# Two-layer trunk with HGRN heads, attention heads and squared-ReLU MLP

A Trainium2 kernel in Tile, and a series of changes to it. Each change is traced through the code, then its result is given.

The kernel records every operation as an `Op` with read and write lists of `Buf` and `Part` objects, and `prog.order()` turns the record into one order in which the instructions are emitted. Each of the two layers projects normalised activations into HGRN and attention heads, adds their output to the residual, and runs an MLP whose up and down products are formed from seven block products each. The matrix operands of the projections and the MLP are split into a high and a low F32R part, so TensorE sums three products into a PSUM bank for each such operand pair. VectorE and ScalarE empty the banks, and DMAs from the SP queue move weights, spills and results. Attention keys pass through the DRAM buffers `qk_st[1, u]`, which `Head.k` loads back, and each tile takes a place in its tag's `COUNT` slots at its first write.

## The inputs

The reference program's inputs, by name, type and shape:

~~~text
x: float32 [1, 1024, 1024]
norm_mix: float32 [2, 1024]
w_in: float32 [2, 1024, 3584]
attn_out_gain: float32 [2, 512]
hgrn_lb_logits: float32 [2, 512]
hgrn_out_gain: float32 [2, 128]
w_out: float32 [2, 1024, 1024]
norm_mlp: float32 [2, 1024]
w_up: float32 [2, 1024, 4096]
w_down: float32 [2, 4096, 1024]
norm_final: float32 [1024]
~~~

## The kernel

This version passes the check below. Parts that the changes do not touch are left out, as marked.

~~~python
import heapq
import itertools
from contextlib import ExitStack
import numpy as np
import concourse.bass as bass
import concourse.tile as tile
from concourse import mybir
from concourse._compat import with_exitstack
F32 = mybir.dt.float32
F32R = mybir.dt.float32r
U32 = mybir.dt.uint32
AF = mybir.ActivationFunctionType
OP = mybir.AluOpType
D = 1024
S = 1024
L = 2
AH = 8
HH = 4
EPS = 1e-6
NEG = -1e30
KT = D // 128
NH = 2
W = 512
Q = 256
G_IN, G_OUT, G_UP, G_DN = 14, 4, 16, 16
G_LAYER = G_IN + G_OUT + G_UP + G_DN
SIDE = (0, 1)
LEVELS = (1, 2, 4, 8, 16, 32, 64)
MASKED = 5
EARLY = 10
COUNT = {"kk": 4, "slot": 69, "raw": 4, "trig": 2, "whi": 8, "wlo": 8, "ls": 4, "last": 2, "row": 2, "rc": 4, "z": 2, "gemm": 3, "sc": 2, "tr": 2, "acc": 1,
         "dram": 1 << 20, "const": 1 << 20}
LOOKAHEAD = {"PE": 60e3, "SP": 36e3}
PATIENCE = 5e3
RELEASE = {"PE": 200.0, "ACT": 190.0, "DVE": 190.0, "SP": 900.0}
TABLES = {"ln": "natural_log_exp_and_others", "sig": "sigmoid_and_others"}
def weave(*parts):
    live = [[0, *p] if isinstance(p, tuple) else [0, p, 1] for p in parts]
    while live:
        part = min(live, key=lambda p: p[0] / p[2])
        part[0] += 1
        if next(part[1], live) is live:
            live.remove(part)
class Buf:
    def __init__(self, name, tag, shape, dt, width=None):
        self.name, self.tag, self.shape, self.dt, self.width = name, tag, shape, dt, width
        self.tile, self.writers, self.readers, self.left = None, [], [], 0
        self.first, self.last, self.taken = None, None, False
    def __getitem__(self, key):
        return self.tile[key]
    @property
    def t(self):
        return self.tile if self.width is None else self.tile[:, :self.width]
class Part:
    def __init__(self, buf, start, stop):
        self.buf, self.start, self.stop = buf, start, stop
        self.writers, self.readers = [], []
    @classmethod
    def of(cls, buf, start, stop):
        part = cls(buf, start, stop)
        part.writers, part.readers = list(buf.writers), list(buf.readers)
        return part
    @property
    def t(self):
        return self.buf.tile[:, self.start:self.stop]
    def __getitem__(self, key):
        return self.t[key]
class Op:
    def __init__(self, index, engines, writes, reads, emit, table, join):
        self.index, self.engines, self.emit, self.table = index, engines, emit, table
        base = [getattr(b, "buf", b) for b in writes + reads]
        self.bufs = list(dict.fromkeys(base))
        self.preds, self.succs, self.writes, self.fresh = set(), [], list(dict.fromkeys(base[:len(writes)])), []
        self.ready, self.start, self.on = 0.0, None, None
        for b in reads:
            self.preds.update(b.writers)
            b.readers.append(self)
        for b in self.writes:
            if b.first is None:
                b.first = index
        for b in writes:
            self.preds.update(b.readers)
            if join:
                b.writers = b.writers + [self]
            else:
                self.preds.update(b.writers)
                b.writers, b.readers = [self], []
        self.preds.discard(self)
        for b in self.bufs:
            b.left += 1
            b.last = index
        for p in self.preds:
            p.succs.append(self)
        self.waiting = len(self.preds)
class Program:
    LATENCY = {"PE": 210.0, "ACT": 190.0, "DVE": 190.0, "SP": 1800.0}
    TABLE = 1280.0
    def __init__(self):
        self.ops = []
    def op(self, eng, cost, writes, reads, emit, table=None, join=False):
        engines = eng if isinstance(eng, dict) else {eng: cost}
        self.ops.append(Op(len(self.ops), engines, list(writes), list(reads), emit, table, join))
    def order(self):
# ... lines 104 to 127 left out
        for o in self.ops:
            if not o.waiting:
                arrive(o)
        now, done, out = 0.0, 0, []
        while done < len(self.ops):
# ... lines 133 to 192 left out
            if kind == "end":
# ... lines 194 to 199 left out
                for s in o.succs:
                    lag = 0.0 if s.engines.keys() == {o.on} and o.on != "SP" else self.LATENCY[o.on]
                    s.ready = max(s.ready, now + lag)
                    s.waiting -= 1
                    if not s.waiting:
                        seq += 1
                        heapq.heappush(events, (max(now, s.ready), seq, "ready", s))
# ... lines 207 to 214 left out
def trunk(ctx: ExitStack, tc: tile.TileContext, xT, wts, cols, trig, toep, lmask, ident_d, out):
    nc = tc.nc
    V, A, PE = nc.vector, nc.scalar, nc.tensor
    ctx.enter_context(tc.manual_schedule())
    const = ctx.enter_context(tc.tile_pool(name="const", bufs=1))
    sbuf = ctx.enter_context(tc.tile_pool(name="sbuf", bufs=1))
    psum = ctx.enter_context(tc.tile_pool(name="psum", bufs=1, space=bass.MemoryType.PSUM))
    dram = ctx.enter_context(tc.tile_pool(name="dram", bufs=1, space=bass.MemoryType.DRAM))
    pools = {t: sbuf for t in COUNT}
    pools.update({t: psum for t in ("gemm", "sc", "tr", "acc")}, dram=dram, const=const)
    C_MIX, C_MLP, C_FIN, C_ATT, C_HG, C_LB = 0, 16, 32, 40, 48, 50
# ... lines 226 to 240 left out
    def col(i):
        return colt[:, i:i + 1]
    def slot(name, dt=F32, shape=None, width=None):
        return Buf(name, "slot", shape or [128, W], dt, width)
    def bank(name, tag, width=None):
        return Buf(name, tag, [128, W], F32, width)
    def c_mm(n):
        return max(107.0, 2.3 + n / 2.4)
    def c_act(n):
        return 80.0 + 0.833 * n
    def c_tt(n):
        return 65.0 + 1.042 * n
    def c_ts(n):
        return 65.0 + 0.521 * n
    def tt(dst, a, b, kind, n=W, extra=()):
        op("DVE", c_tt(n), [dst[0]], [x[0] for x in (a, b) if x[0] is not None] + list(extra),
           lambda e: V.tensor_tensor(dst[1](), a[1](), b[1](), op=kind))
    def whole(b):
        return b, lambda: b.t
    def act(dst, src, func, n=W, bias=None, scale=1.0, table=None):
        op("ACT", c_act(n), [dst], [src] + ([bias] if bias else []),
           lambda e: A.activation(dst.t, src.t, func, bias=bias.t if bias else 0.0, scale=scale), table)
# ... lines 263 to 271 left out
    def hilo(src, name, pair=False):
# ... lines 273 to 278 left out
        return hi, lo
    def load(dst, view, src, nbytes, src_buf=None, join=False):
        op("SP", max(650.0, nbytes / 360.0), [dst], [src_buf] if src_buf else [], lambda e: nc.sync.dma_start(view(), src()), join=join)
    class Group:
        def __init__(self, g, name):
            self.g, self.name, self.pieces, self.halves = g, name, {}, {}
        def raw(self, i):
            h, j = divmod(i, 2)
            if h not in self.halves:
                raw = self.halves[h] = Buf(self.name, "raw", [128, 1024], F32)
                load(raw, lambda: raw.t, lambda: wts[self.g][:, h * 1024:(h + 1) * 1024], 1 << 19)
            raw = self.halves[h]
            return raw, lambda: raw[:, j * 512:(j + 1) * 512]
# ... lines 292 to 295 left out
    def parts(src, name):
        hi, lo = Buf(name + "h", "whi", [128, 512], F32R), Buf(name + "l", "wlo", [128, 512], F32R)
        split(whole(hi), whole(lo), src, 512)
        return hi, lo
    def gemm(ps, pieces, xs, ts=slice(0, W)):
        n = len(xs)
        for k0 in range(0, n, 2):
            (wh, wl), xx = pieces[k0 // 4], xs[k0:k0 + 2]
            def emit(e, k0=k0, wh=wh, wl=wl, xx=xx):
                for j in range(2):
                    k = k0 + j
                    cs = slice(k % 4 * 128, k % 4 * 128 + 128)
                    xh, xl = xx[j]
                    PE.matmul(ps.t, lhsT=wh[:, cs], rhs=xh[:, ts], start=k == 0, stop=False)
                    PE.matmul(ps.t, lhsT=wh[:, cs], rhs=xl[:, ts], start=False, stop=False)
                    PE.matmul(ps.t, lhsT=wl[:, cs], rhs=xh[:, ts], start=False, stop=k == n - 1)
            op("PE", 6 * c_mm(ts.stop - ts.start), [ps], [wh, wl] + [b for x in xx for b in x], emit)
    def gemm8(ps, grp, m, hf, acts):
        gemm(ps, [grp.piece(2 * m), grp.piece(2 * m + 1)], [x[hf] for x in acts])
    def gemm4(ps, grps, m, hf, acts, ts=slice(0, W)):
        gemm(ps, [grps[m // 4].piece(m % 4)], [x[hf] for x in acts], ts)
    def gemm_tok(ps, grp, acts, blk, j):
        hf, c = divmod(blk, 4)
        ts = slice(c * 128, (c + 1) * 128)
        for k0 in range(0, KT, 2):
            wh, wl = grp.piece(k0 // 2)
            xs = [acts[k][hf] for k in range(k0, k0 + 2)]
            def emit(e, k0=k0, xs=xs, wh=wh, wl=wl):
                o = ps[:, j * 256:(j + 1) * 256]
                for i in range(2):
                    cs = slice(i * 256, (i + 1) * 256)
                    xh, xl = xs[i][0][:, ts], xs[i][1][:, ts]
                    PE.matmul(o, lhsT=xh, rhs=wh[:, cs], start=k0 + i == 0, stop=False)
                    PE.matmul(o, lhsT=xl, rhs=wh[:, cs], start=False, stop=False)
                    PE.matmul(o, lhsT=xh, rhs=wl[:, cs], start=False, stop=k0 + i == KT - 1)
            op("PE", 6 * c_mm(256), [ps], [wh, wl] + [b for x in xs for b in x], emit)
    class Squares:
        def __init__(self, name, width=None):
            self.name, self.width, self.acc = name, width, None
        def add(self, x):
            sq, n = slot(self.name + "sq", width=self.width), self.width or W
            act(sq, x, AF.Square, n)
# ... lines 338 to 345 left out
                def emit(e):
                    PE.matmul(ps.t, lhsT=ones_r.t, rhs=ah.t, start=True, stop=False)
                    PE.matmul(ps.t, lhsT=ones_r.t, rhs=al.t, start=False, stop=True)
# ... lines 349 to 366 left out
    def norm_in(l, xs, hf, hs, rs, xsaved):
# ... lines 368 to 372 left out
        for k in range(KT):
            x, hi, lo = xs[k][hf], slot(f"n{l}{k}_{hf}h", F32R), slot(f"n{l}{k}_{hf}l", F32R)
            def gain(c=C_MIX + l * KT + k):
                return col(c)
            scaled(whole(hi), whole(lo), whole(x), gain, colt)
# ... lines 378 to 381 left out
        def emit(e):
            for c in range(4):
                PE.transpose(pt[:, c:c + 1], r[0:1, c * 128:(c + 1) * 128], ident[0:1, 0:1])
# ... lines 385 to 387 left out
        yield
    def norm_out(xs, t0, width=W):
        r = rstd(xs[4:] + xs[:4], D, "fin", width=width)
        yield
        if width == Q:
            pairs = []
            for k in range(0, KT, 2):
                y = slot("y", shape=[128, 2, Q])
                for i in range(2):
                    op("ACT", c_act(Q) + 110, [y], [xs[k + i], colt], lambda e, y=y, i=i, k=k + i: A.activation(
                        y[:, i], xs[k].t, AF.Copy, scale=col(C_FIN + k)), join=True)
                pairs.append(y)
            for k, y in zip(range(0, KT, 2), pairs):
                tt(whole(y), whole(y), (r, lambda: r.t[:, None, :].to_broadcast([128, 2, Q])), OP.mult)
                op("SP", 730.0, [], [y], lambda e, k=k, y=y: nc.sync.dma_start(
                    out[k * 128:(k + 2) * 128, t0:t0 + Q].rearrange("(i p) t -> p i t", i=2), y.t))
                yield
            return
        for k in (4, 5, 6, 7, 0, 1, 2, 3):
            y = slot("y", width=width)
            stt(whole(y), whole(xs[k]), lambda k=k: col(C_FIN + k), whole(r), width)
            op("SP", 730.0, [], [y],
               lambda e, k=k, y=y: nc.sync.dma_start(out[k * 128:(k + 1) * 128, t0:t0 + width], y.t))
            yield
    def table():
        return [[None] * NH for _ in range(KT)]
    def rows(k, hf):
        return slice(k * 128, (k + 1) * 128), slice(hf * W, (hf + 1) * W)
    def load_x(src, k, hf):
        x = slot(f"x{k}_{hf}")
        i, j = rows(k, hf)
# ... lines 419 to 430 left out
    def emit(e):
        for _ in range(11):
            PE.matmul(warm[:, 0:128], lhsT=ones.t, rhs=ones.t, start=True, stop=True)
# ... lines 434 to 465 left out
    for l in range(L):
# ... lines 467 to 469 left out
        def hgrn_proj(p, pr):
# ... lines 471 to 497 left out
            for hf in range(NH):
                pr["v", hf] = []
                for cc in range(2):
# ... lines 501 to 504 left out
                    for j in range(2):
                        def emit(e, v=v, ps=ps, j=j, c=cc * 2 + j, rc=rc):
                            src = ps[:, j * 256:(j + 1) * 256].rearrange("p (m d) -> p m d", m=2)
                            if e == "DVE":
                                V.tensor_scalar(v[:, j], src, rc[:, c:c + 1], None, op0=OP.mult)
                            else:
                                A.activation(v[:, j], src, AF.Copy, scale=rc[:, c:c + 1])
# ... lines 512 to 527 left out
            def emit(e):
                for c in range(n):
                    cs = slice(c * 128, (c + 1) * 128)
                    if transpose:
                        PE.transpose(dst[:, cs], a(c, cs), ident.t)
                    else:
                        PE.matmul(dst[:, cs], lhsT=a(c, cs), rhs=b(c, cs), start=True, stop=True)
            op("PE", n * (109.0 if transpose else 218.0), [dst], reads + [ident] * transpose, emit)
        def hgrn_rec(p, pr):
            for m in range(2):
                h = 2 * p + m
                last = None
                for hf in range(NH):
# ... lines 541 to 552 left out
                        def emit(e, pa=pa, z=z, k=k, g=g):
                            for c in range(2):
                                PE.matmul(pa[:, c * 192:c * 192 + 192], lhsT=k[:, (2 * g + c) * 128:(2 * g + c + 1) * 128],
                                          rhs=z[:, 2 * g + c, :], start=True, stop=True)
# ... lines 557 to 566 left out
                    for i, b in enumerate(LEVELS):
# ... lines 568 to 574 left out
                            def emit(e, pa=pa, k=k, q=q, b=b, by_half=by_half):
                                for c in range(4):
                                    PE.matmul(pa[0:128 - b, c * 64:c * 64 + 64], lhsT=k[:, c * 128:c * 128 + 128 - b],
                                              rhs=by_half(q)[:, c, :, 1, :], start=True, stop=True)
# ... lines 579 to 585 left out
                        else:
                            def emit(e, pa=pa, k=k, q=q, b=b):
                                for j in range(0, W, 2 * b):
                                    r = j % 128
                                    PE.matmul(pa[r:r + b, j // 2:j // 2 + b], lhsT=k[:, j:j + b], rhs=q[:, j + b:j + 2 * b],
                                              start=True, stop=True)
                            op("PE", 4 * 109.0, [pa], [k, q], emit)
                            for r in range(0, 128, 2 * b):
# ... lines 594 to 600 left out
                                op({"DVE": c_tt(4 * b), "ACT": c_act(4 * b)}, 0, [at], [pa, at], keep)
                        def half(x, s, b=b):
                            return lambda: x.t.rearrange("p (n s b) -> p n s b", s=2, b=b)[:, :, s, :]
                        def part(s, b=b, nb=nb, tv=tv):
                            return lambda: tv().rearrange("p (n s) -> p n s", s=2)[:, :, s:s + 1].to_broadcast([128, nb, b])
# ... lines 606 to 627 left out
                    for c in range(nc_):
                        dst = (lambda c=c, st=st: st[:, (c + 1) * 128:(c + 2) * 128]) if c < 3 else (lambda last=last: last.t)
                        src = (lambda c=c, st=st: st[:, c * 128:(c + 1) * 128]) if c else (start_ and (lambda s=start_: s.t))
                        sb = st if c else start_
                        db = st if c < 3 else last
                        def emit(e, dst=dst, src=src, c=c, pkv=pkv, tots=tots, decay=decay):
                            kv = pkv[:, c * 128:(c + 1) * 128]
                            if src is None:
                                V.tensor_copy(dst(), kv)
                            else:
                                V.scalar_tensor_tensor(dst(), src(), tots[:, decay + c:decay + c + 1], kv,
                                                       op0=OP.mult, op1=OP.add)
                        op("DVE", 260.0, [db], [pkv, tots] + ([sb] if sb else []), emit)
                    po = bank("po", "acc")
                    def emit(e, po=po, v=v, at=at, st=st, start_=start_, q=q):
                        for c in range(4):
                            cs = slice(c * 128, (c + 1) * 128)
                            sc = st[:, cs] if c else start_ and start_.t
                            PE.matmul(po[:, cs], lhsT=v(c), rhs=at[:, cs], start=True, stop=sc is None)
                            if sc is not None:
                                PE.matmul(po[:, cs], lhsT=sc, rhs=q[:, cs], start=False, stop=True)
                    op("PE", 8 * 218.0, [po], v2 + [at, st, q] + ([start_] if start_ else []), emit)
                    r = rstd([po], 128, "ho", True)
                    t = slot("ho")
                    stt(whole(t), whole(po), lambda l=l: col(C_HG + l), whole(r))
                    tt(whole(t), whole(t), whole(gt), OP.mult)
                    keep_ = []
                    for y in hilo(t, "mh"):
                        d = Buf(f"mh{l}_{h}_{hf}_{len(keep_)}", "dram", [128, W], F32)
                        load(d, lambda d=d: d.t, lambda y=y: y.t.bitcast(F32), 1 << 18, y)
                        keep_.append(d)
                    hout[h][hf] = keep_
                    yield
        def tokens(t):
            return t, lambda: t.t.rearrange("p (a r) -> p a r", r=4)
        def by_residue(t):
            return t, lambda: t.t.rearrange("p (r a) -> p a r", r=4)
        def attn_proj(u):
            grp = [Group(g0 + 8 + 3 * u + j, f"w{l}a{u}{j}") for j in range(3)]
            q4[u] = Buf(f"q4{l}{u}", "dram", [2, 32, 2, 4, W], F32)
            for hf in range(NH):
                trg = []
                for i in range(2):
                    t = Buf("trig", "trig", [128, W], F32)
                    load(t, lambda t=t: t.t, lambda i=i, hf=hf: trig[i][:, hf * W:(hf + 1) * W], 1 << 18)
                    tt(whole(t), whole(t), whole(rs[hf][0]), OP.mult)
                    trg.append(t)
                cs_, sn_ = trg
                for j in range(2):
                    pa = bank("psa", "gemm")
                    gemm8(pa, grp[j], 0, hf, hs)
                    pb = bank("psb", "gemm")
                    gemm8(pb, grp[j], 1, hf, hs)
                    t1, t2, t3, t4 = slot("t1"), slot("t2"), slot("t3"), slot("t4")
                    tt(whole(t1), whole(pa), whole(cs_), OP.mult)
                    tt(whole(t3), whole(pa), whole(sn_), OP.mult)
                    tt(whole(t2), whole(pb), whole(sn_), OP.mult)
                    tt(whole(t4), whole(pb), whole(cs_), OP.mult)
                    if j == 0:
                        tt(whole(t1), whole(t1), whole(t2), OP.subtract)
                        tt(whole(t3), whole(t3), whole(t4), OP.add)
                    else:
                        k1, k3 = slot("kp"), slot("kp")
                        tt(by_residue(k1), tokens(t1), tokens(t2), OP.subtract)
                        tt(by_residue(k3), tokens(t3), tokens(t4), OP.add)
                        t1, t3 = k1, k3
                    if j == 0:
                        qk_st[0, u, hf] = Buf(f"q{l}{u}{hf}", "dram", [2, 32, 2, 4, W], F32)
                    elif hf == 0:
                        qk_st[1, u] = [Buf(f"k{part}{l}{u}", "dram", [32, 2, 4, S], F32) for part in "hl"]
                    for o, t in ((0, t1), (1, t3)):
                        th, tl = hilo(t, "rt")
                        for part, y in enumerate((th, tl)):
                            if j == 0:
                                d = qk_st[0, u, hf]
                                load(d, lambda d=d, o=o, part=part: d[part, :, o], lambda y=y: y.t.bitcast(F32), 1 << 18, y, True)
                            else:
                                d = qk_st[1, u][part]
                                load(d, lambda d=d, o=o, hf=hf: d.t.rearrange("i o h (r a) -> i o h r a", r=4)[
                                    :, o, :, :, hf * 128:hf * 128 + 128], lambda y=y: y.t.bitcast(F32).rearrange(
                                        "p (r a) -> p r a", r=4), 1 << 18, y, True)
                        if j == 0 and hf == 1:
                            for part, y in enumerate((th, tl)):
                                z = slot("rp", F32R)
                                op("ACT", c_act(W), [z], [y], lambda e, z=z, y=y: A.copy(
                                    z.t.rearrange("p (r a) -> p r a", r=4), y.t.bitcast(F32).rearrange("p (a r) -> p r a", r=4)))
                                load(q4[u], lambda d=q4[u], o=o, part=part: d[part, :, o], lambda z=z: z.t.bitcast(F32),
                                     1 << 18, z, True)
                    yield
                    yield
            for b2 in range(4):
                ps = bank("psva", "gemm")
                for j in range(2):
                    gemm_tok(ps, grp[2], hs, b2 * 2 + j, j)
                for j in range(2):
                    t = slot("vv", F32R, shape=[128, 4, 128])
                    def src(ps=ps, j=j):
                        return ps[:, j * 256:(j + 1) * 256].rearrange("p (h d) -> p h d", h=4)
                    rc, c = rs[b2 // 2][1], b2 % 2 * 2 + j
                    scaled((t, lambda t=t: t[:, :, 0:64]), (t, lambda t=t: t[:, :, 64:128]), (ps, src),
                           lambda rc=rc, c=c: rc[:, c:c + 1], rc, 256)
                    vv[u, 2 * b2 + j] = t
                    if b2 % 2 == j == 0:
                        vd[u, b2 // 2] = Buf(f"v{l}{u}{b2}", "dram", [W, W], F32)
                    d, o = vd[u, b2 // 2], (b2 % 2 * 2 + j) * 128
                    load(d, lambda d=d, o=o: d[o:o + 128, :], lambda t=t: t.t.rearrange("p h d -> p (h d)").bitcast(F32),
                         1 << 18, t, True)
                yield
        def strided_values(u, x):
            if (u, x) not in vs4:
                vs4[u, x] = []
                for d in vd[u, 0], vd[u, 1]:
# ... lines 740 to 744 left out
        class Head:
            def __init__(self, h):
                self.u, self.hq, self.tiles = *divmod(h, 4), {}
# ... lines 748 to 754 left out
            def k(self, part):
                if (1, part) not in self.tiles:
                    t = self.tiles[1, part] = Buf("k", "kk", [128, S], F32R)
                    d = qk_st[1, self.u][part]
                    for i in range(2):
                        load(t, lambda i=i: t[64 * i:64 * i + 64, :].bitcast(F32),
                             lambda: d.t.rearrange("r o h t -> (r o) h t")[:, self.hq], 1 << 18, d, True)
                return self.tiles[1, part]
            def q4(self):
                return self.get(2, q4[self.u])
        def blocks(hd, n):
            for x in (n % 2 * 2, n % 2 * 2 + 1):
                if n < 2:
                    yield hd.q(0), 128 * x, slice(0, 128 * x + 128), 384 - 128 * x
                elif n < 4:
                    yield hd.q(1), 128 * x, slice(384 + 128 * x, 640 + 128 * x), 512
                else:
                    yield hd.q4(), 128 * x, slice(x, S, 4), 768
        class Stats:
            def __init__(self):
                self.buf, self.parts = Buf("ls", "ls", [128, 32], F32), {}
            def part(self, i):
                return self.parts.setdefault(i, Part(self.buf, i, i + 1))
            def all(self, cs):
                return [p for i, p in self.parts.items() if cs.start <= i < cs.stop]
        def scores(hd, n, st, at):
            sp, t, ps = [], None, None
            k2 = [hd.k(part) for part in range(2)]
            for i, (q, q0, keys, x0) in enumerate(blocks(hd, n)):
                w = len(range(*keys.indices(S)))
                if t is None or o + w > W:
                    t, ps, o = slot("sp"), bank("sc", "sc"), 0
                def emit(e, ps=ps, q=q, q0=q0, keys=keys, o=o, w=w):
                    for part, k in enumerate(k2):
                        dst, src = ps[:, o:o + w], k.t.rearrange("p (r a) -> p r a", r=4)
                        if keys.step:
                            src = src[:, keys.start]
                        else:
                            src = src[:, :, keys.start // 4:keys.stop // 4]
                        PE.matmul(dst, lhsT=q[:, q0:q0 + 128], rhs=src, start=part == 0, stop=part == 1)
                op("PE", 2 * c_mm(w), [ps], [q] + k2, emit, join=o > 0)
                def emit(e, ps=ps, t=t, o=o, w=w, m=st.part(at + i), x0=x0, step=keys.step):
                    s, dst, bias = ps[:, o:o + w], t[:, o:o + w], tpt[:, x0:x0 + w]
                    if not step:
                        s = s.rearrange("p (r a) -> p a r", r=4)
                        dst, bias = (x.rearrange("p (a r) -> p a r", r=4) for x in (dst, bias))
                    V.tensor_tensor_reduce(dst, s, bias, -0.125, 3e38, OP.add, OP.min, m.t)
                op("DVE", c_tt(w), [t, st.part(at + i)], [ps, tpt], emit, join=True)
                sp.append((t, o, w))
                o += w
            return sp
        def soft(sp, st, at):
            for i, (t, o, w) in enumerate(sp):
                m, sum_ = st.part(at + i), st.part(at + 8 + i)
                op("ACT", c_act(w) + 190, [t, sum_], [t, m], lambda e, t=t, o=o, w=w, m=m, sum_=sum_: A.activation(
                    t[:, o:o + w], t[:, o:o + w], AF.Exp, bias=m.t, scale=-1.0, accum_out=sum_.t), "ln", True)
        def rows_of(st, cs):
            n = cs.stop - cs.start
            pt = bank("lt", "tr")
            op("PE", 109.0, [pt], [*st.all(cs), ident], lambda e: PE.transpose(pt[0:n, 0:128], st.buf[:, cs], ident.t))
            row = Buf("lrow", "row", [32, 128], F32)
            op("ACT", c_act(128), [row], [pt], lambda e: A.copy(row[0:n, :], pt[0:n, 0:128]))
            d = Buf(f"l{next(serial)}", "dram", [n, 128], F32)
            load(d, lambda: d.t, lambda: row[0:n, :], 512 * n, row)
            return d
        def spread(d, s, name):
            rb = slot(name)
            for i in range(2):
                load(rb, lambda i=i: rb[64 * i:64 * i + 64, :],
                     lambda i=i: d[8 * s + 4 * i:8 * s + 4 * i + 4, :].rearrange("a b -> (a b)")[None].to_broadcast([64, W]),
                     1 << 17, d, True)
            return rb
        def divide(st, ar):
            cs = slice(8, 16)
            op("DVE", 110.0, st.all(cs), st.all(cs), lambda e: V.reciprocal(st.buf[:, cs], st.buf[:, cs]))
            rb = spread(rows_of(st, cs), 0, "rb")
            tt(whole(ar), whole(ar), whole(rb), OP.mult)
        def merge(st, ar, ar4):
            d = rows_of(st, slice(0, 32))
            ml, w = slot("ml", shape=[128, 4, 128]), slot("mw", shape=[128, 4, 128])
# ... lines 835 to 843 left out
            def v(s):
                return w, lambda: w[0:8, s, :].rearrange("p (a r) -> p a r", r=4)
            def both(x, s, step=1):
                return x[0:8, s:s + step + 1:step, :]
            tt(v(0), local(0), far(2), OP.min, 128)
# ... lines 849 to 867 left out
                    def part(i, x=x):
                        return x, lambda: x.t.rearrange("p (r h a) -> p r h a", r=2, h=2)[:, :, i, :]
# ... lines 870 to 876 left out
            def emit(e):
                for i, (t, o, _) in enumerate(sp):
                    for c in range(2):
                        PE.transpose(pt[:, i * 256 + c * 128:i * 256 + c * 128 + 128], t[:, o + c * 128:o + c * 128 + 128], ident.t)
# ... lines 881 to 883 left out
                def part(h, pp=pp):
                    return pp, lambda: pp.t.rearrange("p (c h a) -> p c h a", c=2, h=2)[:, :, h]
                split(part(0), part(1), (pt, lambda i=i: pt[:, i * 256:i * 256 + 256].rearrange("p (c a) -> p c a", c=2)), 256)
                vs = strided_values(u, x + i)
                def emit(e, pp=pp, vs=vs, i=i):
                    for c, v in enumerate(vs):
                        PE.matmul(po[:, i * 256:i * 256 + 256], lhsT=v[:, hq, :], rhs=pp[:, c * 256:c * 256 + 256],
                                  start=c == 0, stop=c == 1)
# ... lines 892 to 912 left out
                def emit(e, pt=pt, trs=trs):
                    for at, (i, kb) in enumerate(trs):
                        t, o, w = sp[i]
                        PE.transpose(pt[:, at * 128:at * 128 + 128], t[:, o + kb * 128:o + kb * 128 + 128], ident.t)
# ... lines 917 to 920 left out
                def emit(e, ph=ph, pl=pl, prods=prods, bi=bi):
                    at = 0
                    for vi, (v, c, w) in enumerate(prods):
                        first = (vi % 2 if n > 3 else vi + bi) == 0
                        final = vi % 2 == 1 if n > 3 else vi == len(prods) - 1 and bi == len(todo) - 1
                        for p in ph, pl:
                            PE.matmul(po[:, c:c + w], lhsT=v[:, hq, :], rhs=p[:, at:at + w], start=first and p is ph,
                                      stop=final and p is pl)
                        at += w
# ... lines 930 to 1008 left out
        hf32, xmid = table(), table()
        def norm_up(hf):
            for k in range(KT):
                d, x = Buf(f"xm{l}_{k}_{hf}", "dram", [128, W], F32), xs[k][hf]
                load(d, lambda d=d: d.t, lambda x=x: x.t, 1 << 18, x)
                xmid[k][hf] = d
            r = rstd([xs[k][hf] for k in range(KT)], D, f"m{l}", True)
            yield
            for p in range(4):
                for k in (p, p + 4):
                    t = hf32[k][hf] = slot("mt")
                    stt(whole(t), whole(xs[k][hf]), lambda c=C_MLP + l * KT + k: col(c), whole(r))
                if hf == 0:
                    bo["11"].append(hilo(hf32[p][0], "b11", p < COUNT["kk"]))
                    bo["21"].append(hilo(hf32[p + 4][0], "b21"))
                else:
                    (b11, b12), (b21, b22) = hf32[p], hf32[p + 4]
                    bo["22"].append(hilo(b22, "b22"))
                    t3 = slot("t3")
                    tt(whole(t3), whole(b22), whole(b12), OP.subtract)
                    bo["t3"].append(hilo(t3, "bt3"))
                    tt(whole(b12), whole(b12), whole(b11), OP.subtract)
                    bo["t1"].append(hilo(b12, "bt1"))
                    tt(whole(b22), whole(b22), whole(b12), OP.subtract)
                    bo["t2"].append(hilo(b22, "bt2"))
                    tt(whole(b21), whole(b21), whole(b22), OP.subtract)
                    bo["t4"].append(hilo(b21, "bt4"))
                yield
# ... lines 1037 to 1041 left out
            def emit(e):
                A.activation(t.t, (src or t).t, AF.Relu)
                A.activation(t.t, t.t, AF.Square)
            op("ACT", 2 * c_act(W) + 170, [t], [src or t], emit)
        def group_up(j):
            return Group(g0 + G_IN + G_OUT + j, f"w{l}u{j}")
        def add_product(ps, piece, b, first=True):
            wh, wl = piece
            for k0 in range(0, 4, 2):
                xx = bo[b][k0:k0 + 2]
                def emit(e, k0=k0, xx=xx):
                    for k, (xh, xl) in enumerate(xx, k0):
                        cs = slice(k * 128, k * 128 + 128)
                        PE.matmul(ps.t, lhsT=wh[:, cs], rhs=xh.t, start=first and k == 0, stop=False, skip_group_check=True)
                        PE.matmul(ps.t, lhsT=wh[:, cs], rhs=xl.t, start=False, stop=False, skip_group_check=True)
                        PE.matmul(ps.t, lhsT=wl[:, cs], rhs=xh.t, start=False, stop=k == 3, skip_group_check=True)
# ... lines 1058 to 1083 left out
        m1s = {}
        def up_early():
            for j in range(EARLY):
                grp = group_up(j)
# ... lines 1088 to 1113 left out
        def up_all(j):
            grp = group_up(j)
            sums = sums_of(grp)
            m1, u2, u3, c11, c12, c21, c22 = (slot(n) for n in ("m1", "u2", "u3", "c11", "c12", "c21", "c22"))
            chain = product(grp.piece(0), "11", "gemm")
            act(m1, chain, AF.Copy)
            tt(whole(c11), whole(m1), whole(product(grp.piece(1), "21", "sc")), OP.add)
            relu2(c11)
            spill("11", j, c11)
            add_product(chain, next(sums), "t2", False)
            act(u2, chain, AF.Copy)
            p = product(next(sums), "t1", "tr")
            add_product(chain, next(sums), "t3", False)
            act(u3, chain, AF.Copy)
            tt(whole(c22), whole(u3), whole(p), OP.add)
            relu2(c22)
            spill("22", j, c22)
            add_product(chain, grp.piece(3), "t4", False)
            relu2(c21, chain)
            spill("21", j, c21)
            add_product(p, next(sums), "22", False)
            tt(whole(c12), whole(u2), whole(p), OP.add)
            relu2(c12)
            operands(j, c11, c12, c21, c22)
        weave((out_part(0, xs, (1,)), 8), (norm_up(0), 5))
        weave((up_early(), 10), (norm_up(1), 5))
        for j in range(16):
            if j < EARLY:
                up_rest(j)
            else:
                up_all(j)
        xs = table()
        g = g0 + G_IN + G_OUT + G_UP
        sums = [slot("s") for _ in range(16)]
        def raw(j, c, n, name):
            t = Buf(f"w{l}d{name}{j}", "raw", [128, 512 * n], F32)
            load(t, lambda: t.t, lambda at=g + j: wts[at][:, 512 * c:512 * (c + n)], n << 18)
            return [(t, lambda i=i: t[:, 512 * i:512 * i + 512]) for i in range(n)]
        def w_s1(j):
            a21, a22 = raw(j, 2, 2, "b")
            tt(whole(sums[j]), a21, a22, OP.add)
            return whole(sums[j])
        def w_11(j):
            a11, = raw(j, 1, 1, "a")
            tt(whole(sums[j]), whole(sums[j]), a11, OP.subtract)
            return a11
        def w_s3(j):
            a11, a21 = raw(j, 1, 2, "c")
            t = slot("s3")
            tt(whole(t), a11, a21, OP.subtract)
            return whole(t)
        def w_s4(j):
            a12, = raw(j, 0, 1, "d")
            tt(whole(sums[j]), a12, whole(sums[j]), OP.subtract)
            return whole(sums[j])
        def down(n, weight, banks, into, first=True, tail=0, ends=(None,)):
            def operands(j):
                t = slot("al")
                load(t, lambda t=t: t.t, lambda d=ao[n][j]: d.t, 1 << 18, ao[n][j])
                return *hilo(t, "a"), *parts(weight(j), f"w{l}d{n}{j}")
            def step(j, q, th, tl, wh, wl, end=None):
                ps, ts = banks[q], slice(0, W)
                if end:
                    ps, ts = end[q][1], slice(end[q][1].start, end[q][1].stop)
                def emit(e, cs=slice(q * 128, q * 128 + 128)):
                    PE.matmul(ps.t, lhsT=wh[:, cs], rhs=th.t[:, ts], start=first and j == 0, stop=False, skip_group_check=True)
                    PE.matmul(ps.t, lhsT=wh[:, cs], rhs=tl.t[:, ts], start=False, stop=False, skip_group_check=True)
                    PE.matmul(ps.t, lhsT=wl[:, cs], rhs=th.t[:, ts], start=False, stop=j == 15, skip_group_check=True)
                op("PE", 3 * c_mm(ts.stop - ts.start), [ps], [wh, wl, th, tl], emit)
                if j < 15:
                    return
                if end:
                    x = end[q][0]
                    tt(whole(x), whole(x), whole(ps), OP.add, Q)
                    return
                for half, hf in into:
                    m = 4 * half + q
                    if xs[m][hf] is None:
                        xs[m][hf] = load_x(xmid, m, hf)
                    tt(whole(xs[m][hf]), whole(xs[m][hf]), whole(ps), OP.add)
            together = 16 - tail
            for j in range(together):
                have = operands(j)
                for q in range(4):
                    step(j, q, *have)
                yield
            have = [operands(j) for j in range(together, 16)]
            for end in ends if tail else ():
                if end:
                    (half, hf), = into
                    for m in range(KT):
                        ps = [Part.of(banks[m % 4], end.start, end.stop)] if m // 4 == half else []
                        xend[end.start].append([Part.of(xs[m][hf], end.start, end.stop), *ps])
                for q in range(4):
                    for j in range(together, 16):
                        step(j, q, *have[j - together], end and xend[end.start][4 * half:4 * half + 4])
                    yield
        def banks(*tags):
            return [bank("psd", t) for t in tags]
        some, rest = ("gemm", "gemm", "gemm", "acc"), ("sc", "sc", "tr", "tr")
        weave(down("t1", w_s1, banks(*rest), ((1, 1), (0, 1))))
        chain = banks(*some)
        weave(down("11", w_11, chain, ((0, 0),)))
        weave(down("t2", lambda j: whole(sums[j]), chain, ((0, 1),), False))
        weave(down("t3", w_s3, chain, ((1, 1),), False))
        weave(down("t4", lambda j: raw(j, 3, 1, "e")[0], chain, ((1, 0),), False))
        weave(down("21", lambda j: raw(j, 0, 1, "f")[0], banks(*rest), ((0, 0),)))
        xend = {0: [], Q: []}
        last = l + 1 == L
        if last:
            for m in range(4):
                if xs[m][1] is None:
                    xs[m][1] = load_x(xmid, m, 1)
        final = down("22", w_s4, banks(*some), ((0, 1),), tail=4, ends=(slice(0, Q), slice(Q, W)) if last else (None,))
        if not last:
            hs, rs, xsaved = table(), {}, table()
            after = [norm_in(l + 1, xs, hf, hs, rs, xsaved) for hf in range(NH)]
            weave((final, 16), (after[0], 9))
            weave(after[1])
            continue
        weave((final, 16), (norm_out([x[0] for x in xs], 0), 9))
        for t0 in 0, Q:
            weave(norm_out([x[0] for x in xend[t0]], W + t0, Q))
    loaded = "ln"
    for o in prog.order():
        for b in o.fresh:
            single = b.tag in ("dram", "const")
            b.tile = pools[b.tag].tile(b.shape, b.dt, name=b.name, tag=b.name if single else b.tag,
                                       bufs=1 if single else COUNT[b.tag])
        if o.on == "ACT" and o.table and o.table != loaded:
            loaded = o.table
            A.preload_act_table_set(TABLES[o.table])
        o.emit(o.on)
def _constants():
    half = 32
    inv = (np.float32(10000.0) ** (-np.arange(half, dtype=np.float32) / np.float32(half))).astype(np.float32)
    ang = np.arange(S, dtype=np.float32)[:, None] * inv[None, :]
    trig = np.stack([np.repeat(np.cos(ang).T, 4, axis=0), np.repeat(np.sin(ang).T, 4, axis=0)]).astype(np.float32)
    i = np.arange(128)[:, None]
    d = np.concatenate([384 + i - np.arange(512), 128 + i - np.arange(256), 4 * (128 + i - np.arange(256))], axis=1)
# ... lines 1254 to 1260 left out
    for n, b in enumerate(LEVELS[:MASKED]):
        odd = i[(i // b) % 2 == 1]
        lm[:, n, :] = (j // (2 * b) == odd // (2 * b)) & ((j // b) % 2 == 0)
    return trig, toep, lm, np.eye(128, dtype=np.float32)
def _lay_out(a):
    w_in, w_out, w_up, w_down = (a[n] for n in ("w_in", "w_out", "w_up", "w_down"))
# ... lines 1267 to 1304 left out
def kernel(**inputs):
# ... lines 1306 to 1312 left out
    for name, v in (("x", xT), ("wts", wts), ("cols", cols), ("trig", trig), ("toep", toep), ("lm", lm),
                    ("eye", eye)):
        arrays[f"in_{name}_dram"] = v
        args.append(nc.dram_tensor(f"in_{name}_dram", v.shape, mybir.dt.from_np(v.dtype), kind="ExternalInput").ap())
    args.append(nc.dram_tensor("out_0_dram", (D, S), F32, kind="ExternalOutput").ap())
# ... lines 1318 to 1322 left out
~~~

## The check

Each version is built for the chip and then run in the instruction-level simulator with its race detector on. The run must end, and the outputs must be finite and agree with the reference within bounds. A version can fail by a data race (a PSUM bank conflict among them), a semaphore race, a deadlock, NaN or inf, wrong values, a read of memory that it has not written, or a refusal by the build. The simulator fills memory that was never written with NaN and refuses most reads of bytes that still belong to an earlier tile. Tile gives a tile its slot at its first write; tiles of one tag take their slots in the order in which the code first writes them, while other ready work may be reordered; a deadlock over slots is found when the kernel is built.

## Change 1, to the kernel above

This one passes the check and is taken as given; a later change starts from it.

~~~diff
--- before.py
+++ after.py
@@ -28,7 +28,7 @@
 LEVELS = (1, 2, 4, 8, 16, 32, 64)
 MASKED = 5
 EARLY = 10
-COUNT = {"kk": 4, "slot": 69, "raw": 4, "trig": 2, "whi": 8, "wlo": 8, "ls": 4, "last": 2, "row": 2, "rc": 4, "z": 2, "gemm": 3, "sc": 2, "tr": 2, "acc": 1,
+COUNT = {"kk": 3, "slot": 71, "raw": 4, "trig": 2, "whi": 8, "wlo": 8, "ls": 4, "last": 2, "row": 2, "rc": 4, "z": 2, "gemm": 3, "sc": 2, "tr": 2, "acc": 1,
          "dram": 1 << 20, "const": 1 << 20}
 LOOKAHEAD = {"PE": 60e3, "SP": 36e3}
 PATIENCE = 5e3
~~~

## Change 2, on top of change 1

This one passes the check and is taken as given; some later changes start from it.

~~~diff
--- before.py
+++ after.py
@@ -658,10 +658,6 @@
                         keep_.append(d)
                     hout[h][hf] = keep_
                     yield
-        def tokens(t):
-            return t, lambda: t.t.rearrange("p (a r) -> p a r", r=4)
-        def by_residue(t):
-            return t, lambda: t.t.rearrange("p (r a) -> p a r", r=4)
         def attn_proj(u):
             grp = [Group(g0 + 8 + 3 * u + j, f"w{l}a{u}{j}") for j in range(3)]
             q4[u] = Buf(f"q4{l}{u}", "dram", [2, 32, 2, 4, W], F32)
@@ -683,14 +679,8 @@
                     tt(whole(t3), whole(pa), whole(sn_), OP.mult)
                     tt(whole(t2), whole(pb), whole(sn_), OP.mult)
                     tt(whole(t4), whole(pb), whole(cs_), OP.mult)
-                    if j == 0:
-                        tt(whole(t1), whole(t1), whole(t2), OP.subtract)
-                        tt(whole(t3), whole(t3), whole(t4), OP.add)
-                    else:
-                        k1, k3 = slot("kp"), slot("kp")
-                        tt(by_residue(k1), tokens(t1), tokens(t2), OP.subtract)
-                        tt(by_residue(k3), tokens(t3), tokens(t4), OP.add)
-                        t1, t3 = k1, k3
+                    tt(whole(t1), whole(t1), whole(t2), OP.subtract)
+                    tt(whole(t3), whole(t3), whole(t4), OP.add)
                     if j == 0:
                         qk_st[0, u, hf] = Buf(f"q{l}{u}{hf}", "dram", [2, 32, 2, 4, W], F32)
                     elif hf == 0:
@@ -703,9 +693,8 @@
                                 load(d, lambda d=d, o=o, part=part: d[part, :, o], lambda y=y: y.t.bitcast(F32), 1 << 18, y, True)
                             else:
                                 d = qk_st[1, u][part]
-                                load(d, lambda d=d, o=o, hf=hf: d.t.rearrange("i o h (r a) -> i o h r a", r=4)[
-                                    :, o, :, :, hf * 128:hf * 128 + 128], lambda y=y: y.t.bitcast(F32).rearrange(
-                                        "p (r a) -> p r a", r=4), 1 << 18, y, True)
+                                load(d, lambda d=d, o=o, hf=hf: d[:, o, :, hf * W:(hf + 1) * W], lambda y=y: y.t.bitcast(F32),
+                                     1 << 18, y, True)
                         if j == 0 and hf == 1:
                             for part, y in enumerate((th, tl)):
                                 z = slot("rp", F32R)
@@ -786,19 +775,11 @@
                     t, ps, o = slot("sp"), bank("sc", "sc"), 0
                 def emit(e, ps=ps, q=q, q0=q0, keys=keys, o=o, w=w):
                     for part, k in enumerate(k2):
-                        dst, src = ps[:, o:o + w], k.t.rearrange("p (r a) -> p r a", r=4)
-                        if keys.step:
-                            src = src[:, keys.start]
-                        else:
-                            src = src[:, :, keys.start // 4:keys.stop // 4]
-                        PE.matmul(dst, lhsT=q[:, q0:q0 + 128], rhs=src, start=part == 0, stop=part == 1)
+                        PE.matmul(ps[:, o:o + w], lhsT=q[:, q0:q0 + 128], rhs=k[:, keys], start=part == 0, stop=part == 1)
                 op("PE", 2 * c_mm(w), [ps], [q] + k2, emit, join=o > 0)
-                def emit(e, ps=ps, t=t, o=o, w=w, m=st.part(at + i), x0=x0, step=keys.step):
-                    s, dst, bias = ps[:, o:o + w], t[:, o:o + w], tpt[:, x0:x0 + w]
-                    if not step:
-                        s = s.rearrange("p (r a) -> p a r", r=4)
-                        dst, bias = (x.rearrange("p (a r) -> p a r", r=4) for x in (dst, bias))
-                    V.tensor_tensor_reduce(dst, s, bias, -0.125, 3e38, OP.add, OP.min, m.t)
+                def emit(e, ps=ps, t=t, o=o, w=w, m=st.part(at + i), x0=x0):
+                    V.tensor_tensor_reduce(t[:, o:o + w], ps[:, o:o + w], tpt[:, x0:x0 + w], -0.125, 3e38,
+                                           OP.add, OP.min, m.t)
                 op("DVE", c_tt(w), [t, st.part(at + i)], [ps, tpt], emit, join=True)
                 sp.append((t, o, w))
                 o += w
@@ -1136,7 +1117,8 @@
             relu2(c12)
             operands(j, c11, c12, c21, c22)
         weave((out_part(0, xs, (1,)), 8), (norm_up(0), 5))
-        weave((up_early(), 10), (norm_up(1), 5))
+        weave(up_early())
+        weave(norm_up(1))
         for j in range(16):
             if j < EARLY:
                 up_rest(j)
~~~

## Change 3, on top of change 2

~~~diff
--- before.py
+++ after.py
@@ -55,11 +55,6 @@
     def __init__(self, buf, start, stop):
         self.buf, self.start, self.stop = buf, start, stop
         self.writers, self.readers = [], []
-    @classmethod
-    def of(cls, buf, start, stop):
-        part = cls(buf, start, stop)
-        part.writers, part.readers = list(buf.writers), list(buf.readers)
-        return part
     @property
     def t(self):
         return self.buf.tile[:, self.start:self.stop]
@@ -1153,20 +1148,14 @@
                 t = slot("al")
                 load(t, lambda t=t: t.t, lambda d=ao[n][j]: d.t, 1 << 18, ao[n][j])
                 return *hilo(t, "a"), *parts(weight(j), f"w{l}d{n}{j}")
-            def step(j, q, th, tl, wh, wl, end=None):
-                ps, ts = banks[q], slice(0, W)
-                if end:
-                    ps, ts = end[q][1], slice(end[q][1].start, end[q][1].stop)
+            def step(j, q, th, tl, wh, wl):
+                ps = banks[q]
                 def emit(e, cs=slice(q * 128, q * 128 + 128)):
-                    PE.matmul(ps.t, lhsT=wh[:, cs], rhs=th.t[:, ts], start=first and j == 0, stop=False, skip_group_check=True)
-                    PE.matmul(ps.t, lhsT=wh[:, cs], rhs=tl.t[:, ts], start=False, stop=False, skip_group_check=True)
-                    PE.matmul(ps.t, lhsT=wl[:, cs], rhs=th.t[:, ts], start=False, stop=j == 15, skip_group_check=True)
-                op("PE", 3 * c_mm(ts.stop - ts.start), [ps], [wh, wl, th, tl], emit)
+                    PE.matmul(ps.t, lhsT=wh[:, cs], rhs=th.t, start=first and j == 0, stop=False, skip_group_check=True)
+                    PE.matmul(ps.t, lhsT=wh[:, cs], rhs=tl.t, start=False, stop=False, skip_group_check=True)
+                    PE.matmul(ps.t, lhsT=wl[:, cs], rhs=th.t, start=False, stop=j == 15, skip_group_check=True)
+                op("PE", 3 * c_mm(W), [ps], [wh, wl, th, tl], emit)
                 if j < 15:
-                    return
-                if end:
-                    x = end[q][0]
-                    tt(whole(x), whole(x), whole(ps), OP.add, Q)
                     return
                 for half, hf in into:
                     m = 4 * half + q
@@ -1180,16 +1169,10 @@
                     step(j, q, *have)
                 yield
             have = [operands(j) for j in range(together, 16)]
-            for end in ends if tail else ():
-                if end:
-                    (half, hf), = into
-                    for m in range(KT):
-                        ps = [Part.of(banks[m % 4], end.start, end.stop)] if m // 4 == half else []
-                        xend[end.start].append([Part.of(xs[m][hf], end.start, end.stop), *ps])
-                for q in range(4):
-                    for j in range(together, 16):
-                        step(j, q, *have[j - together], end and xend[end.start][4 * half:4 * half + 4])
-                    yield
+            for q in range(4) if tail else ():
+                for j in range(together, 16):
+                    step(j, q, *have[j - together])
+                yield
         def banks(*tags):
             return [bank("psd", t) for t in tags]
         some, rest = ("gemm", "gemm", "gemm", "acc"), ("sc", "sc", "tr", "tr")
@@ -1200,22 +1183,15 @@
         weave(down("t3", w_s3, chain, ((1, 1),), False))
         weave(down("t4", lambda j: raw(j, 3, 1, "e")[0], chain, ((1, 0),), False))
         weave(down("21", lambda j: raw(j, 0, 1, "f")[0], banks(*rest), ((0, 0),)))
-        xend = {0: [], Q: []}
-        last = l + 1 == L
-        if last:
-            for m in range(4):
-                if xs[m][1] is None:
-                    xs[m][1] = load_x(xmid, m, 1)
-        final = down("22", w_s4, banks(*some), ((0, 1),), tail=4, ends=(slice(0, Q), slice(Q, W)) if last else (None,))
-        if not last:
+        final = down("22", w_s4, banks(*some), ((0, 1),), tail=4)
+        if l + 1 < L:
             hs, rs, xsaved = table(), {}, table()
             after = [norm_in(l + 1, xs, hf, hs, rs, xsaved) for hf in range(NH)]
             weave((final, 16), (after[0], 9))
             weave(after[1])
             continue
         weave((final, 16), (norm_out([x[0] for x in xs], 0), 9))
-        for t0 in 0, Q:
-            weave(norm_out([x[0] for x in xend[t0]], W + t0, Q))
+        weave(norm_out([x[1] for x in xs], W))
     loaded = "ln"
     for o in prog.order():
         for b in o.fresh:
~~~

The change removes the split of the last layer's closing `down("22", ...)` into two column ranges, and calls `norm_out` once at full width for the second half. Two things are to be checked: whether every `xs[m][1]` carries its last addition when `norm_out` reads it, and whether the full-width `norm_out` gets its `slot` and PSUM buffers without a cycle of waits.

`xs = table()` starts empty, and the first call, `down("t1", ...)` with `((1, 1), (0, 1))`, loads all eight `xs[m][1]` and adds to them. `"t2"` then adds to rows 0 to 3, `"t3"` to rows 4 to 7, and `final` adds to rows 0 to 3, once per `q` at `j` = 15. Each addition is a `tt` on the whole `Buf`, which makes it that Buf's writer. `weave((final, 16), ...)` returns only when both generators have ended, so the second `norm_out` is recorded after all of them. Its `rstd(xs[4:] + xs[:4], ...)` and `stt(whole(y), whole(xs[k]), ...)` name the same Bufs and therefore follow the last additions.

`slot` and `bank` allocate `[128, W]` whatever `width` is, so full width enlarges no such tile. The first half runs this generator at the same width while sixteen `xs` tiles and `down`'s operands are live. Besides the buffers of `rstd`, the second call has eight `xs[m][1]` and eight `y` among 71 slots. Each `y` is released by its store, which needs no later tile, and `final`'s banks are released by its additions. The two calls that it replaces asked for four `y` each and ran `rstd` twice, so the demand does not grow and no new circle closes.

Verdict: it passes the check.

Result: the version passed the check.

## Change 4, to the kernel above

~~~diff
--- before.py
+++ after.py
@@ -703,9 +703,8 @@
                                 load(d, lambda d=d, o=o, part=part: d[part, :, o], lambda y=y: y.t.bitcast(F32), 1 << 18, y, True)
                             else:
                                 d = qk_st[1, u][part]
-                                load(d, lambda d=d, o=o, hf=hf: d.t.rearrange("i o h (r a) -> i o h r a", r=4)[
-                                    :, o, :, :, hf * 128:hf * 128 + 128], lambda y=y: y.t.bitcast(F32).rearrange(
-                                        "p (r a) -> p r a", r=4), 1 << 18, y, True)
+                                load(d, lambda d=d, o=o, hf=hf: d[:, o, :, hf * W:(hf + 1) * W], lambda y=y: y.t.bitcast(F32),
+                                     1 << 18, y, True)
                         if j == 0 and hf == 1:
                             for part, y in enumerate((th, tl)):
                                 z = slot("rp", F32R)
~~~

The change stores each half of `k` into `qk_st[1, u]` as one contiguous run of `W` columns instead of four runs of 128. Two things are to be checked: whether the column order in `qk_st[1, u]` is the one `scores` reads through `"p (r a) -> p r a"`, and whether the stores of both halves together fill all `S` columns before `Head.k` loads them.

`tt(by_residue(k1), tokens(t1), tokens(t2), OP.subtract)` puts token 4a + r of a half into column 128r + a. The new store copies these 512 columns unchanged to `hf * W`, so DRAM column 512·hf + 128r + a holds token 512·hf + 4a + r. `scores` views the loaded tile as `"p (r a) -> p r a"` with 256 columns per residue, and so takes column 256R + A for token 4A + R. Column 256 holds token 2 and is read as token 1. Column 512 holds token 512 and is read as token 2.

The two halves fill columns 0 to 511 and 512 to 1023 for both `o` and both parts. The stores join as writers of the Buf that `Head.k` loads, so all 1024 columns are written and finite.

For `n` = 0, `x` = 0, `src[:, :, 0:32]` takes columns 512 to 543 as tokens 2, 6, ..., 126, but they hold tokens 512, 516, ..., 636. These scores get the bias of the early tokens from `tpt`, and their weights stand at those tokens' positions. The attention output is wrong.

Verdict: it gives wrong values.

Result: the version gave wrong values.

~~~text
output 0 (1, 1024, 1024): relative error 7.511e-01 (under 2e-2 is asked for); farthest at (0, 769, 127): 93.28671264648438 for -6.750363349914551
~~~

## Change 5, on top of change 2

~~~diff
--- before.py
+++ after.py
@@ -658,6 +658,10 @@
                         keep_.append(d)
                     hout[h][hf] = keep_
                     yield
+        def tokens(t):
+            return t, lambda: t.t.rearrange("p (a r) -> p a r", r=4)
+        def by_residue(t):
+            return t, lambda: t.t.rearrange("p (r a) -> p a r", r=4)
         def attn_proj(u):
             grp = [Group(g0 + 8 + 3 * u + j, f"w{l}a{u}{j}") for j in range(3)]
             q4[u] = Buf(f"q4{l}{u}", "dram", [2, 32, 2, 4, W], F32)
@@ -679,8 +683,14 @@
                     tt(whole(t3), whole(pa), whole(sn_), OP.mult)
                     tt(whole(t2), whole(pb), whole(sn_), OP.mult)
                     tt(whole(t4), whole(pb), whole(cs_), OP.mult)
-                    tt(whole(t1), whole(t1), whole(t2), OP.subtract)
-                    tt(whole(t3), whole(t3), whole(t4), OP.add)
+                    if j == 0:
+                        tt(whole(t1), whole(t1), whole(t2), OP.subtract)
+                        tt(whole(t3), whole(t3), whole(t4), OP.add)
+                    else:
+                        k1, k3 = slot("kp"), slot("kp")
+                        tt(by_residue(k1), tokens(t1), tokens(t2), OP.subtract)
+                        tt(by_residue(k3), tokens(t3), tokens(t4), OP.add)
+                        t1, t3 = k1, k3
                     if j == 0:
                         qk_st[0, u, hf] = Buf(f"q{l}{u}{hf}", "dram", [2, 32, 2, 4, W], F32)
                     elif hf == 0:
@@ -693,8 +703,9 @@
                                 load(d, lambda d=d, o=o, part=part: d[part, :, o], lambda y=y: y.t.bitcast(F32), 1 << 18, y, True)
                             else:
                                 d = qk_st[1, u][part]
-                                load(d, lambda d=d, o=o, hf=hf: d[:, o, :, hf * W:(hf + 1) * W], lambda y=y: y.t.bitcast(F32),
-                                     1 << 18, y, True)
+                                load(d, lambda d=d, o=o, hf=hf: d.t.rearrange("i o h (r a) -> i o h r a", r=4)[
+                                    :, o, :, :, hf * 128:hf * 128 + 128], lambda y=y: y.t.bitcast(F32).rearrange(
+                                        "p (r a) -> p r a", r=4), 1 << 18, y, True)
                         if j == 0 and hf == 1:
                             for part, y in enumerate((th, tl)):
                                 z = slot("rp", F32R)
~~~

The change restores the `by_residue` writes of `k` into `kp` buffers and the store of four 128-column runs per half, leaving `scores` as it is. Two things are to be checked: whether the column order in `qk_st[1, u]` is the one `k[:, keys]` and `tpt` assume in `scores`, and whether the added `kp` buffers fit in the 71 `slot` buffers.

`by_residue(k1)` again writes token 4a + r of a half to column 128r + a, and the store spreads each run of 128 to `hf * 128` within its residue. DRAM column 256R + A therefore holds token 4A + R. `scores` still multiplies by `k[:, keys]`, where `blocks` gives `keys` in token numbers, and adds `tpt[:, x0:x0 + w]` column by column. For `n` = 0, `x` = 0 the slice is 0 to 127 and `x0` is 384, so column c gets the bias for distance i − c. Column c now holds token 4c: queries 0 to 127 score tokens 0, 4, ..., 508 as if they were tokens 0 to 127. The strided `slice(1, S, 4)` starts with columns 1, 5, 9, which hold tokens 4, 20, 36 instead of 1, 5, 9.

The `kp` buffers add two slots per half. `t1` to `t4` have no reader after the two `kp` writes, so their four slots come back at that point.

The values are stored by token in `vv` and `vd`, so each misplaced weight multiplies another token's value. Every key column is written, so the output is finite but wrong.

Verdict: it gives wrong values.

Result: the version gave wrong values.

~~~text
output 0 (1, 1024, 1024): relative error 8.474e-01 (under 2e-2 is asked for); farthest at (0, 692, 728): 74.17668151855469 for -31.006267547607422
~~~
